# A change to a kernel

A Trainium2 kernel in Tile. Each change is traced through the code before it is run; then its result is given, and at the end why.

## The inputs

From the reference program:

~~~python
D_MODEL = 1024
BATCH = 1
SEQ = 512
DEPTH = 1
GRID_W = 64
NA_HEADS = 8
NA_HEAD_DIM = 64
NA_WIN_H_MAX = 8
NA_WIN_W = 16
NA_WIDTH = NA_HEADS * NA_HEAD_DIM
MLA_HEADS = 8
MLA_Q_RANK = 384
MLA_KV_RANK = 256
MLA_NOPE_DIM = 64
MLA_ROPE_DIM = 32
MLA_V_DIM = 64
MLA_WIDTH = MLA_HEADS * MLA_V_DIM
ROPE_BASE = 10000.0
Q_BLOCK = 128
MIX_WIDTH = NA_WIDTH + MLA_WIDTH
IN_PROJ_WIDTH = 3 * NA_WIDTH + MLA_Q_RANK + MLA_KV_RANK + MLA_ROPE_DIM
PEER_HEADS = 8
PEER_N_KEYS = 128
PEER_N_EXPERTS = PEER_N_KEYS * PEER_N_KEYS
PEER_KEY_DIM = 256
PEER_TOPK = 16
PEER_CHUNK = 128
PLE_DIM = 256
DN_ALPHA = float((2 * DEPTH) ** 0.25)
DN_BETA = float((8 * DEPTH) ** -0.25)
LN_EPS = 1e-5
kernel_name = "hybrid_na_mla_peer_deepnorm_block"
_drawn_inputs = setup_inputs
def setup_inputs(seed: int = 0) -> dict:
    key = jax.random.key(seed)
    ks = jax.random.split(key, 24)
    f32 = jnp.float32
    nrm = lambda k, shape, sc: jax.random.normal(k, shape, f32) * sc
    D = D_MODEL
    qd = MLA_NOPE_DIM + MLA_ROPE_DIM
    return {
        "x": nrm(ks[0], (BATCH, SEQ, D), 1.0),
        "p": nrm(ks[1], (DEPTH, BATCH, SEQ, PLE_DIM), 1.0),
        "emb_ln_g": 1.0 + nrm(ks[2], (D,), 0.02),
        "emb_ln_b": nrm(ks[3], (D,), 0.02),
        "w_in": nrm(ks[4], (DEPTH, D, IN_PROJ_WIDTH), D ** -0.5),
        "mla_q_norm_g": 1.0 + nrm(ks[5], (DEPTH, MLA_Q_RANK), 0.02),
        "mla_kv_norm_g": 1.0 + nrm(ks[6], (DEPTH, MLA_KV_RANK), 0.02),
        "w_uq": nrm(ks[7], (DEPTH, MLA_Q_RANK, MLA_HEADS * qd), MLA_Q_RANK ** -0.5),
        "w_ukv": nrm(ks[8], (DEPTH, MLA_KV_RANK, MLA_HEADS * (MLA_NOPE_DIM + MLA_V_DIM)), MLA_KV_RANK ** -0.5),
        "na_rpb": nrm(ks[9], (DEPTH, NA_HEADS, 2 * NA_WIN_H_MAX - 1, 2 * NA_WIN_W - 1), 0.5),
        "w_o": nrm(ks[10], (DEPTH, MIX_WIDTH, D), MIX_WIDTH ** -0.5 * DN_BETA),
        "ln1_g": 1.0 + nrm(ks[11], (DEPTH, D), 0.02),
        "ln1_b": nrm(ks[12], (DEPTH, D), 0.02),
        "peer_w_q": nrm(ks[13], (DEPTH, D, PEER_HEADS * PEER_KEY_DIM), D ** -0.5),
        "peer_sub_keys": nrm(ks[14], (DEPTH, 2, PEER_N_KEYS, PEER_KEY_DIM // 2), (PEER_KEY_DIM // 2) ** -0.5),
        "peer_u": nrm(ks[15], (DEPTH, PEER_N_EXPERTS, D), D ** -0.5),
        "peer_v": nrm(ks[16], (DEPTH, PEER_N_EXPERTS, D), DN_BETA * PEER_HEADS ** -0.5),
        "ple_w": nrm(ks[17], (DEPTH, PLE_DIM, D), PLE_DIM ** -0.5 * DN_BETA),
        "ple_gate_w": nrm(ks[18], (DEPTH, D, D), D ** -0.5),
        "ple_gate_b": nrm(ks[19], (DEPTH, D), 0.02),
        "ln2_g": 1.0 + nrm(ks[20], (DEPTH, D), 0.02),
        "ln2_b": nrm(ks[21], (DEPTH, D), 0.02),
    }
def setup_inputs(seed=0):
    import zlib
    import numpy as np
    out = dict(_drawn_inputs(seed))
    spreads = {}
    factors = {'mla_q_norm_g': 8.0,
     'mla_kv_norm_g': 8.0,
     'ple_gate_b': 28.182,
     'ln2_g': 8.746,
     'ln2_b': 8.128,
     'na_rpb': 4.672}
    for name, (base, spread) in spreads.items():
        noise = np.random.default_rng([zlib.crc32(name.encode()), seed]).standard_normal(out[name].shape)
        drawn = base * np.exp(spread * noise) if base else spread * noise
        out[name] = __import__('jax').numpy.asarray(drawn.astype(out[name].dtype))
    for name, factor in factors.items():
        out[name] = (out[name] * factor).astype(out[name].dtype)
    return out
~~~

## The kernel

This version passes the check below. Parts that the changes do not touch are left out, as marked.

~~~python
import math
from contextlib import ExitStack
import concourse.bass as bass
import concourse.tile as tile
from concourse import mybir
from concourse._compat import with_exitstack
from concourse.masks import make_identity
F32 = mybir.dt.float32
F32R = mybir.dt.float32r
I32 = mybir.dt.int32
F16 = mybir.dt.float16
U32 = mybir.dt.uint32
AF = mybir.ActivationFunctionType
OP = mybir.AluOpType
AX = mybir.AxisListType
PSUM = bass.MemoryType.PSUM
D = 1024
T = 512
GRID_W = 64
ROWS = 8
HEADS = 8
NK = 128
TOPK = 16
ALPHA = float(2.0 ** 0.25)
EPS = 1e-5
QD = 96
N_G = 128
N_D = T - N_G
N_S = 128
N_U = N_D - N_S
GT = 32
GB = 8
LEAD = 104
# ... lines 34 to 40 stand in the diff
BESIDE = 26
PRE = BESIDE
OWN = 1.2
OWN_G = 0.7
OWN_G_LATE = 4.0
SEAM = 7.0
WAIT = 8.4
OWN_LATE = 10.0
LATE = 0.57
OT = 8
OV = 5
W_SCALE = 32768.0
G_SPLIT = 1.0
OI_ACT = 2
SPLIT_OH, SPLIT_OJ = 1.0, 0.65
NEG = -1e30
NA_KEYS = 256
NA_FROM = (0, 64, 192, 256)
GATS = 8
NO_GATHER = 1
GE_AHEAD = 3
# ... lines 62 to 67 stand in the diff
GAP_SMALL, GAP_EDGE, GAP_SUMS, GAP_ROUTE = 96, 216, 128, 40
ROW_N = [TOPK // (a + 1) for a in range(TOPK)]
ROW_ST = [sum(ROW_N[:a]) for a in range(TOPK)]
N_CAND = sum(ROW_N)
@with_exitstack
def tile_encoder_layer(ctx: ExitStack, tc: tile.TileContext, A: dict, out: bass.AP):
    nc = tc.nc
    fixed = ctx.enter_context(tc.tile_pool(name="fixed", bufs=1))
    small = ctx.enter_context(tc.tile_pool(name="small", bufs=4))
    small.tile([128, GAP_SMALL], F32, name="gap", bufs=1)
    keep = ctx.enter_context(tc.tile_pool(name="keep", bufs=1))
    psH = ctx.enter_context(tc.tile_pool(name="psH", bufs=2, space=PSUM))
    wst = ctx.enter_context(tc.tile_pool(name="wst", bufs=2))
    dram = ctx.enter_context(tc.tile_pool(name="dram", bufs=1, space=bass.MemoryType.DRAM))
    edge = ctx.enter_context(tc.tile_pool(name="edge", bufs=1, side="right"))
    edge.tile([128, GAP_EDGE], F32, name="edge")
    ones = edge.tile([128, 128], F32, name="ones")
    nc.gpsimd.memset(ones, 1.0)
    ple_dram = dram.tile([4, 128, D], F32, name="ple_dram")
    ident = fixed.tile([128, 128], F32, name="ident")
    make_identity(nc, ident)
    def r32(ap):
        return ap.bitcast(F32)
    turned = []
    def split(hi, lo, src, scale=None):
        if scale is None:
            cut = nc.scalar.copy(hi, src), nc.vector.tensor_tensor(lo, src, r32(hi), op=OP.subtract)
            for ins, prev in zip(cut, turned):
                tc.add_manual_dep(ins.ins, prev.ins.name, mybir.DependencyInfo(mybir.DependencyClass.NoSync,
                                                                               mybir.DependencyReason.DATA),
                                  reason="order")
            return cut
        else:
            nc.scalar.mul(hi, src, scale)
            nc.vector.scalar_tensor_tensor(lo, src, scale, r32(hi), op0=OP.mult, op1=OP.subtract)
    def stream(src, shape, scale=None):
        raw = wst.tile([128] + shape, F32, name="raw", bufs=3)
        nc.sync.dma_start(raw, src)
        hi = wst.tile([128] + shape, F32R, name="whi")
        lo = wst.tile([128] + shape, F32R, name="wlo")
        cut = split(hi, lo, raw, scale)
        return (hi, lo, cut[0]) if cut else (hi, lo)
    def mm3(ps, a, b, start, stop):
        nc.tensor.matmul(ps, a[0], b[0], start=start, stop=False)
        nc.tensor.matmul(ps, a[0], b[1], start=False, stop=False)
        nc.tensor.matmul(ps, a[1], b[0], start=False, stop=stop)
    def rsqrt_refine(y, y0, v, t):
        nc.vector.tensor_tensor(t, v, y0, op=OP.mult)
        nc.vector.tensor_tensor(t, t, y0, op=OP.mult)
        nc.vector.tensor_scalar(t, t, -0.5, 1.5, op0=OP.mult, op1=OP.add)
        nc.vector.tensor_tensor(y, t, y0, op=OP.mult)
    def layer_norm(r, g, b, sums=None, scr=None):
        ys = small.tile([128, 8], F32, name="ln_y")
        ve, sd, y0, y, t, ss = (ys[:, i:i + 1] for i in range(6))
        mu = small.tile([128, 2], F32, name="ln_mu")
        if sums is None:
            st = small.tile([128, 2, 6], F32, name="ln_st")
            for i in range(2):
                nc.vector.bn_stats(st[:, i, :], r[:, i * 512:(i + 1) * 512])
            nc.vector.bn_aggr(mu, st)
            nc.vector.tensor_scalar(ve, mu[:, 1:2], EPS, None, op0=OP.add)
            neg = None
        else:
            neg = mu[:, 1:2]
            nc.vector.tensor_tensor(neg, sums[:, 0:1], sums[:, 1:2], op=OP.add)
            nc.vector.tensor_scalar(neg, neg, -1.0 / D, None, op0=OP.mult)
            sq = wst.tile([128, D], F32, name="raw", bufs=3) if scr is None else scr
            nc.scalar.activation(sq, r, AF.Square, bias=neg, accum_out=ss)
            nc.vector.tensor_scalar(ve, ss, 1.0 / D, EPS, op0=OP.mult, op1=OP.add)
        nc.scalar.sqrt(sd, ve)
        nc.vector.reciprocal(y0, sd)
        rsqrt_refine(y, y0, ve, t)
        if neg is None:
            nc.vector.scalar_tensor_tensor(r, r, mu[:, 0:1], g, op0=OP.subtract, op1=OP.mult)
        else:
            nc.vector.scalar_tensor_tensor(r, r, neg, g, op0=OP.add, op1=OP.mult)
        nc.vector.scalar_tensor_tensor(r, r, y, b, op0=OP.mult, op1=OP.add)
    def row_bcast(pool, src, name, bufs=1):
        t = pool.tile([128, D], F32, name=name, bufs=bufs)
        nc.sync.dma_start(t, bass.AP(tensor=src.tensor, offset=src.offset, ap=[[0, 128], [1, D]]))
# ... lines 148 to 152 left out
    at = pA.enter_context(tc.tile_pool(name="at", bufs=1))
    ps6 = pA.enter_context(tc.tile_pool(name="ps6", bufs=2, space=PSUM))
    def ps_tile(name, bufs=2):
# ... lines 156 to 194 left out
    def run_heads(kinds, feeds, at_unit):
# ... lines 196 to 198 left out
        def step():
            while feeds:
                if next(feeds[0][1], feeds) is not feeds:
                    return True
                feeds.pop(0)
            return False
        for i in range(-2, len(ids) + 1):
            if i + 2 < len(ids):
                u = ids[i + 2]
                while feeds and feeds[0][0] <= 4 * u[0] + u[1] and step():
                    pass
                probs[u] = kinds[u[0]][0](*u[1:])
            fed += kinds[ids[max(0, min(i, len(ids) - 1))][0]][3]
            while fed >= 1:
                step()
                fed -= 1
            if 0 <= i < len(ids):
                kd, m, b, hh = ids[i]
                if kd:
                    pts[ids[i]] = transposed([probs.pop(ids[i])], kinds[kd][2])
                elif hh:
                    pts[kd, m, b] = transposed([probs.pop((kd, m, b, x)) for x in range(2)], kinds[kd][2])
            if i >= 2 and i % 2 == 0:
                kd, m, b, _ = ids[i - 1]
                if kd:
                    kinds[kd][1](m, b, [pts.pop((kd, m, b, hh)) for hh in range(2)])
                elif b % 2:
                    kinds[kd][1](m, b, [pts.pop((kd, m, x)) for x in (b - 1, b)])
            if i in at_unit:
                at_unit[i]()
        while step():
            pass
# ... lines 231 to 236 left out
    with tc.tile_pool(name="ln0", bufs=1, reuse_waits="tile") as ln0, \
# ... lines 238 to 240 left out
        def value_weight(kk):
            raw = wst.tile([128, 2, 512], F32, name="raw", bufs=3) if kk < 3 else ln0.tile([128, 2, 512], F32,
                                                                                         name="vraw3")
            nc.sync.dma_start(raw, A["w_in"][kk * 256:(kk + 1) * 256, 1024:1536].rearrange("(k p) n -> p k n", p=128))
            vraw.append(raw)
# ... lines 246 to 268 left out
            ps = ps_tile("mm")
# ... lines 270 to 293 left out
        def norm_end(c):
            mu, ys = stats.pop(c)
# ... lines 296 to 299 left out
        def turn(c):
            out = []
            for g in range(2):
# ... lines 303 to 307 left out
                out.append((hTh[at_g], hTl[at_g], ps.rearrange("p (a b) -> p a b", b=128)))
# ... lines 309 to 393 left out
    def proj_T(ps, w, m=128):
        for _ in proj_steps(ps, w, m):
            pass
# ... lines 397 to 405 left out
    srcs.append(part_src(A["w_uv"], 0, 512, 2))
    for m in range(4):
        if m % 2 == 0:
            srcs.append(part_src(A["w_qr"], m // 2 * 256, 256, 3))
        srcs += [part_src(A["w_qn"], m * 128, 128, 3), part_src(A["w_uk"], m * 128, 128, 2)]
    ready = []
    def next_weight():
        w = ready.pop() if ready else stream(*srcs.pop(0))
        if srcs:
            ready.append(stream(*srcs.pop(0)))
        return w
    def latent_k(i, lat):
# ... lines 418 to 425 left out
        lat.append((cg, sq))
# ... lines 427 to 509 left out
        ps = ps_tile("mm")
# ... lines 511 to 518 left out
    def na_product(m, b, pts):
# ... lines 520 to 529 left out
        if b == 3:
            split(aTh[:, m, :], aTl[:, m, :], na_pv.pop(m))
# ... lines 532 to 562 left out
        px, py = ps_tile("pj"), ps_tile("pj")
# ... lines 564 to 567 left out
        nc.vector.tensor_tensor(py, py, sinT, op=OP.mult)
        nc.vector.tensor_tensor(t1, t1, py, op=OP.add)
# ... lines 570 to 598 left out
    def mla_scores(m, c, par):
        nonlocal n_sc
# ... lines 601 to 613 left out
    def mla_product(m, c, pts):
# ... lines 615 to 621 left out
        if c == 3:
            split(aTh[:, 4 + m, :], aTl[:, 4 + m, :], mla_pv.pop(m))
    def load_w2():
        for kk in range(4):
            raw = wst.tile([128, 2, 512], F32, name="raw", bufs=3)
            nc.sync.dma_start(raw, A["w_o"][kk * 256:(kk + 1) * 256, 512:1024].rearrange("(k p) n -> p k n", p=128))
            split(late_tiles["w2h"][:, 2 * kk:2 * kk + 2], late_tiles["w2l"][:, 2 * kk:2 * kk + 2], raw)
# ... lines 629 to 639 left out
    with tc.manual_schedule(engines={nc.tensor.engine}):
        lat_k = []
        for part in (latent_k(0, lat_k), latent_k(1, lat_k), na_proj(0)):
            for _ in part:
                pass
        norm = latent_k_norm(lat_k)
        next(norm)
        for _ in rope_key():
            pass
        next(norm)
# ... lines 650 to 655 left out
    ops = [ps_tile("mm"), ps_tile("mm"), ps_tile("pj"), ps_tile("pj")]
# ... lines 657 to 668 left out
    praw = wst.tile([128, 2, T], F32, name="raw", bufs=3)
# ... lines 670 to 683 left out
        ps = ps_tile("mm")
        for k in range(2):
            mm3(ps, (pTh[:, k, cs], pTl[:, k, cs]), (ple_w[0][:, k], ple_w[1][:, k]), k == 0, k == 1)
        pl = aw.tile([128, 512], F32, name="p_exp", bufs=4)
        nc.scalar.copy(pl, ps)
        nc.sync.dma_start(ple_dram[c, :, 512:1024], pl)
    p3.close()
    pA.close()
    NGC, NDC = N_G // 128, N_D // 128
    NTG = N_D // GT
    ts = slice(T - N_U, T)
    u_rows, v_rows = A["u_rows"], A["v_rows"]
    ge_dram = dram.tile([SPILL, 128, N_U], F32, name="ge_dram")
    g_dram = dram.tile([NTG, 128, 128 * GT], F32, name="g_dram")
    pB = ctx.enter_context(tc.tile_pool(name="pB", bufs=1, reuse_waits="tile"))
    base = [pB.tile([128, D], F32, name=f"base_{c}") if c < NGC else h[c] for c in range(4)]
    g_sel = pB.tile([128, NGC, 128], F32, name="g_sel")
    i_sel = pB.tile([128, NGC, 128], I32, name="i_sel")
    hdot = pB.tile([128, NGC, 128], F32, name="hdot")
    pB.tile([128, GAP_SUMS], F32, name="gap")
    ge_t = {}
    def expert_in(i):
        ps = psH.tile([128, 512], F32, name="hp")
        u = stream(A["uT"][i], [8, 128])
        turned[:] = u[2:]
        for k in range(8):
            mm3(ps[:, :N_U], (u[0][:, k], u[1][:, k]), (hTh[:, k, ts], hTl[:, k, ts]), k == 0, k == 7)
        ge = pB.tile([128, N_U], F32, name="ge", bufs=GES)
        nc.scalar.activation(ge, ps[:, :N_U], AF.Gelu)
        if i < SPILL:
            nc.sync.dma_start(ge_dram[i], ge)
        else:
            ge_t[i] = ge
    pX = ctx.enter_context(tc.tile_pool(name="pX", bufs=1, reuse_waits="tile"))
    pK = ctx.enter_context(tc.tile_pool(name="pK", bufs=1, reuse_waits="tile"))
    pW = ctx.enter_context(tc.tile_pool(name="pW", bufs=1, reuse_waits="tile"))
    whole = pW.tile([128, 8, N_U], F32, name="whole")
    pR = ExitStack()
    rt = pR.enter_context(tc.tile_pool(name="rt", bufs=1, reuse_waits="tile"))
    ps6 = pR.enter_context(tc.tile_pool(name="ps6b", bufs=2, space=PSUM, reuse_waits="tile"))
    v_all = rt.tile([128, 4, 8, 2, 16], F32, name="v_all")
    i_all = rt.tile([128, 4, 8, 2, 16], U32, name="i_all")
    rt.tile([128, GAP_ROUTE], F32, name="gap")
    iota_i = rt.tile([128, 128], I32, name="e1")
    nc.gpsimd.iota(iota_i, pattern=[[1, 128]], base=0, channel_multiplier=0)
    iota = edge.tile([128, 128], F32, name="iota")
    nc.vector.tensor_copy(iota, iota_i)
    start_c = rt.tile([128, 16, 8], F16, name="start_c")
    dst_c = rt.tile([128, 16, 8], F16, name="dst_c")
    count_c = rt.tile([128, 16, 8], F16, name="count_c")
    for a in range(16):
        nc.gpsimd.memset(start_c[:, a], float(ROW_ST[a]))
        nc.gpsimd.memset(dst_c[:, a], float(ROW_ST[a] - (ROW_ST[a - 1] if a else 0)))
        nc.gpsimd.memset(count_c[:, a], float(a))
    def top16(vals, idx, src, tmp):
        nc.vector.max(vals[:, 0:8], src)
        nc.vector.max_index(idx[:, 0:8], vals[:, 0:8], src)
        nc.vector.match_replace(tmp, vals[:, 0:8], src, LOW)
        nc.vector.max(vals[:, 8:16], tmp)
        nc.vector.max_index(idx[:, 8:16], vals[:, 8:16], tmp)
    rw = pR.enter_context(tc.tile_pool(name="rw", bufs=1, reuse_waits="tile"))
    h_s = rw.tile([128, D], F32, name="h_s")
    gb = rw.tile([128, D], F32, name="gb")
    for k in range(8):
        nc.gpsimd.tensor_tensor(whole[:, k, :], r32(hTh[:, k, ts]), r32(hTl[:, k, ts]), op=OP.add)
    pQ = ExitStack()
    rq = pQ.enter_context(tc.tile_pool(name="rq", bufs=1, reuse_waits="tile"))
    skT = rq.tile([128, 2, 128], F32, name="skT")
    rq.tile([128, 128], F32, name="tk_t", bufs=2)
    nc.sync.dma_start(skT, A["skT"])
    def sub_scores(g, ps):
        qT = rq.tile([128, 512], F32, name="q_t", bufs=2)
        nc.scalar.copy(qT, ps)
        pt = ps_tile("tr")
        for c in range(4):
            nc.tensor.matmul(pt[:, c * 128:(c + 1) * 128], qT[:, c * 128:(c + 1) * 128], skT[:, g % 2, :],
                             start=True, stop=True)
        s = rq.tile([128, 4, 128], F32, name="sc", bufs=3)
        nc.scalar.copy(s, pt.rearrange("p (c k) -> p c k", c=4))
        for c in range(4):
            tmp = rq.tile([128, 128], F32, name="tk_t", bufs=2)
            top16(v_all[:, c, g // 2, g % 2], i_all[:, c, g // 2, g % 2], s[:, c, :], tmp)
    pb = ExitStack()
# ... lines 767 to 783 stand in the diff
    for g in range(16):
        if g == 6:
            tc.keep_in_program_order(nc.sync.dma_start(gb, bass.AP(
                tensor=A["gate_b"].tensor, offset=A["gate_b"].offset, ap=[[0, 128], [1, D]])))
            nc.sync.dma_start(h_s, h[NGC])
        if g == 1:
            turned.extend(end_of_norm)
        w = stream(A["w_q"][:, g * 128:(g + 1) * 128].rearrange("(k p) n -> p k n", p=128), [8, 128])
        turned.clear()
        if g:
            i, t = next(homes)
            early[i] = t
            tc.keep_in_program_order(nc.sync.dma_start(t, A["uT"][i]))
        ps = ps_tile("mm", 4)
        if g < 2:
            first.append((w, ps))
            if g == 0:
                continue
            for lo in (0, 256):
                for w, ps in first:
                    for k in range(8):
                        mm3(ps[:, lo:lo + 256], (w[0][:, k], w[1][:, k]),
                            (hTh[:, k, lo:lo + 256], hTl[:, k, lo:lo + 256]), k == 0, k == 7)
            for j, (w, ps) in enumerate(first):
                sub_scores(j, ps)
            continue
        for k in range(8):
            mm3(ps, (w[0][:, k], w[1][:, k]), (hTh[:, k, :], hTl[:, k, :]), k == 0, k == 7)
        sub_scores(g, ps)
    pQ.close()
    rg = pR.enter_context(tc.tile_pool(name="rg", bufs=1, reuse_waits="tile"))
    rs = pR.enter_context(tc.tile_pool(name="rs", bufs=1, reuse_waits="tile"))
    def route(c, res):
        v = v_all[:, c]
        cand = rt.tile([128, 8, N_CAND], F32, name="cand")
        def v1(a, na, n):
            return v[:, :, 0, a:a + na].unsqueeze(3).to_broadcast([128, 8, na, n])
        def v2(na, n):
            return v[:, :, 1, 0:n].unsqueeze(2).to_broadcast([128, 8, na, n])
        a = 0
        while a < 16:
            na = sum(1 for x in ROW_N if x == ROW_N[a])
            n = ROW_N[a]
            o = cand[:, :, ROW_ST[a]:ROW_ST[a] + na * n].rearrange("p h (a n) -> p h a n", n=n)
            nc.vector.tensor_tensor(o, v1(a, na, n), v2(na, n), op=OP.add)
            a += na
        yield 1.3
        cv = rt.tile([128, 8, 16], F32, name="cv")
        ci = rt.tile([128, 8, 16], U32, name="ci")
        for hd in range(8):
            tmp = rt.tile([128, N_CAND], F32, name="tk_t2")
            top16(cv[:, hd], ci[:, hd], cand[:, hd, :], tmp)
            yield 0.8
        own = "s" if c == NGC else ""
        gw = g_sel[:, c, :] if c < NGC else rt.tile([128, 128], F32, name="gw" + own)
        g3 = gw.rearrange("p (h k) -> p h k", k=16)
        nc.vector.tensor_tensor(g3, cv, cv[:, :, 0:1].to_broadcast([128, 8, 16]), op=OP.subtract)
        at_c = rt.tile([128, 16, 8], F16, name="at_c")
        nc.vector.tensor_copy(at_c.rearrange("p k h -> p h k"), ci)
        ix = rt.tile([128, 2, 16, 8], F16, name="ix16")
        nc.vector.tensor_copy(ix.rearrange("p s k h -> p h s k"), i_all[:, c])
        d1 = rt.tile([128, 16, 8], F16, name="d1")
        nc.vector.tensor_copy(d1[:, 0], ix[:, 0, 0])
        nc.vector.tensor_tensor(d1[:, 1:16], ix[:, 0, 1:16], ix[:, 0, 0:15], op=OP.subtract)
        wide = [128, 16, 16, 8]
        def by_row(x):
            return x.unsqueeze(2).to_broadcast(wide)
        def by_pick(x):
            return x.unsqueeze(1).to_broadcast(wide)
        def row_sum(m, x, out):
            p = bt.tile(wide, F16, name="oh_j")
            nc.vector.tensor_tensor(p, m, by_row(x), op=OP.mult)
            n = 8
            while n > 1:
                nc.vector.tensor_tensor(p[:, 0:n], p[:, 0:n], p[:, n:2 * n], op=OP.add)
                n //= 2
            nc.vector.tensor_tensor(out, p[:, 0], p[:, 1], op=OP.add)
        gone(3)
        m = bt.tile(wide, F16, name="oh_i")
        nc.vector.tensor_tensor(m, by_pick(at_c), by_row(start_c), op=OP.is_ge)
        yield 2.4
        e1 = rt.tile([128, 128], F32, name="e1" + own)
        gone(4)
        row_sum(m, d1, e1.rearrange("p (h k) -> p k h", k=16))
        yield 2.4
        nc.scalar.activation(gw, gw, AF.Exp)
        first_c = rt.tile([128, 16, 8], F16, name="first_c")
        gone(5)
        row_sum(m, dst_c, first_c)
        yield 2.4
        nc.vector.tensor_tensor(at_c, at_c, first_c, op=OP.subtract)
        gone(6)
        m = bt.tile(wide, F16, name="oh_i")
        nc.vector.tensor_tensor(m, by_pick(at_c), by_row(count_c), op=OP.is_equal)
        gs = rt.tile([128, 16], F32, name="gs")[:, 0:8]
        nc.vector.reduce_sum(gs, g3, axis=AX.X)
        nc.vector.reciprocal(gs, gs)
        nc.vector.tensor_tensor(g3, g3, gs.unsqueeze(2).to_broadcast([128, 8, 16]), op=OP.mult)
        yield 2.0
        e2 = rt.tile([128, 128], F32, name="e2" + own)
        row_sum(m, ix[:, 1], e2.rearrange("p (h k) -> p k h", k=16))
        if c < NGC:
            nc.vector.scalar_tensor_tensor(i_sel[:, c, :], e1, 128.0, e2, op0=OP.mult, op1=OP.add)
        res.extend((e1, e2, gw))
        yield 2.5
    due = AHEAD
    nst = 0
    def run_pe(amount):
        nonlocal due
        due += amount * PACE
        while due > 0:
            done = next(pe_work, 1e9)
            due -= done
        if due < -1e6:
            due = 0.0
    def build_g_split(c, e1, e2, gw):
        nonlocal due, nst
        ps = ps_tile("tr")
        for i, x in enumerate((e1, e2, gw)):
            nc.tensor.transpose(ps[:, i * 128:(i + 1) * 128], x, ident)
        due -= 0.35
        yield None
        e32 = bt.tile([128, 3, 128], F32, name="eT", bufs=1)
        ne = e32[:, 2]
        eT = e32[:, 0:2].rearrange("p a b -> p (a b)").bitcast(F16).rearrange("p (x g s t) -> p x g s t", x=2, s=2, t=OT)
        keys, wt = eT[:, 0], eT[:, 1]
        pairs = bt.tile([128, 128, 2], F16, name="ne", bufs=1)
        nc.vector.tensor_copy(keys.rearrange("p g s t -> p s g t"),
                              ps[:, 0:256].rearrange("p (s g t) -> p s g t", s=2, t=OT))
        w = ps[:, 256:384].rearrange("p (g t) -> p g t", t=OT)
        nc.scalar.mul(wt[:, :, 0], w, W_SCALE)
        nc.scalar.mul(ne, ps[:, 0:128], -1.0)
        nc.vector.tensor_copy(pairs, iota.unsqueeze(2).to_broadcast([128, 128, 2]))
        nc.vector.scalar_tensor_tensor(wt[:, :, 1], w, W_SCALE, wt[:, :, 0], op0=OP.mult, op1=OP.subtract)
        yield 1.2
        np_ = OT // 2
        def products(q, oh, oj):
            out = []
            for r in range(OT // 4):
                ps = ps_tile("tr")
                for i in range(4):
                    a, b = divmod(4 * r + i, 2)
                    for part in range(2):
                        nc.tensor.matmul(ps[:, i * 128:(i + 1) * 128], oj[:, part, a, :, b], oh[:, a, :, b],
                                         start=(part == 0), stop=(part == 1))
                out.append(ps)
            return out
# ... lines 931 to 937 stand in the diff
                x = OT * q % GT + 4 * r
                nc.scalar.mul(stage[:, :, x:x + 4], ps.rearrange("p (t i) -> p i t", t=4), 1.0 / W_SCALE)
            if (q + 1) * OT % GT == 0:
                g = (c - NGC) * (128 // GT) + q * OT // GT
                nc.scalar.dma_start(g_dram[g], stage.rearrange("p i t -> p (i t)"))
        stage = None
        ahead = None
        wide = [128, 2 * np_, 128, 2]
        for q in range(128 // OT):
            oh = bt.tile(wide, F16, name="oh_i")
            by_v = [128, 2 * np_ - OI_ACT, 128, 2]
            nc.vector.tensor_tensor(oh[:, OI_ACT:], pairs.unsqueeze(1).to_broadcast(by_v),
                                    keys[:, q].rearrange("p s (a b) -> p (s a) b", b=2)[:, OI_ACT:].unsqueeze(2)
                                    .to_broadcast(by_v), op=OP.is_equal)
            for i in range(2 * OI_ACT):
                nc.scalar.activation(oh[:, i // 2, :, i % 2], iota, AF.Abs, bias=ne[:, OT * q + i:OT * q + i + 1])
            nc.scalar.activation(oh[:, 0:OI_ACT], oh[:, 0:OI_ACT], AF.Relu, bias=1.0, scale=-1.0)
            if ahead:
                sums = products(*ahead)
                due -= G_SPLIT
            yield SPLIT_OH
            oj = bt.tile([128, 2, np_, 128, 2], F16, name="oh_j")
            for part in range(2):
                nc.vector.tensor_tensor(oj[:, part], oh[:, np_:],
                                        wt[:, q, part].rearrange("p (a b) -> p a b", b=2).unsqueeze(2)
                                        .to_broadcast([128, np_, 128, 2]), op=OP.mult)
                if part == 0:
                    yield SPLIT_OJ
            if ahead:
                leave(ahead[0], sums)
            ahead = (q, oh, oj)
            yield SPLIT_OJ
        sums = products(*ahead)
        due -= G_SPLIT
        yield 0.3
        leave(ahead[0], sums)
    def build_g(c, e1, e2, gw, first):
        nonlocal due, nst
        ps = ps_tile("tr")
        for i, x in enumerate((e1, e2, gw)):
            nc.tensor.transpose(ps[:, i * 128:(i + 1) * 128], x, ident)
        due -= 0.35
        yield None
        eT = bt.tile([128, 3, 128], F32, name="eT", bufs=1)
        nc.vector.tensor_copy(eT, ps[:, 0:384].rearrange("p (a b) -> p a b", b=128))
        yield 0.6
        ne = bt.tile([128, 128], F32, name="ne", bufs=1)
        nc.scalar.mul(ne, ps[:, 0:128], -1.0)
        def products(q, oi, oj):
            out = []
            for r in range(OT // 4):
                ps = ps_tile("tr")
                for i in range(4):
                    nc.tensor.matmul(ps[:, i * 128:(i + 1) * 128], oj[:, 4 * r + i, :], oi[:, 4 * r + i, :],
                                     start=True, stop=True)
                out.append(ps)
            return out
# ... lines 995 to 1001 stand in the diff
                x = OT * q % GT + 4 * r
                nc.scalar.copy(stage[:, :, x:x + 4], ps.rearrange("p (t i) -> p i t", t=4))
            if (q + 1) * OT % GT == 0:
                g = (c - NGC) * (128 // GT) + q * OT // GT
                if c == NGC:
                    nc.scalar.copy(first_g[:, g], stage[:, SPILL:SPILL + GB, :])
                nc.scalar.dma_start(g_dram[g], stage.rearrange("p i t -> p (i t)"))
        stage = None
        ahead = None
        for q in range(128 // OT):
            t0 = OT * q
            oi = bt.tile([128, OT, 128], F32, name="oh_i")
            nc.vector.tensor_tensor(oi[:, 0:first], iota.unsqueeze(1).to_broadcast([128, first, 128]),
                                    eT[:, 0, t0:t0 + first].unsqueeze(2).to_broadcast([128, first, 128]),
                                    op=OP.is_equal)
            for i in range(first, OT):
                nc.scalar.activation(oi[:, i], iota, AF.Abs, bias=ne[:, t0 + i:t0 + i + 1])
            nc.scalar.activation(oi[:, first:OT], oi[:, first:OT], AF.Relu, bias=1.0, scale=-1.0)
            if ahead:
                sums = products(*ahead)
                due -= 1.8
            yield 0.15 * first
            oj = bt.tile([128, OT, 128], F32, name="oh_j")
            for i in range(OT):
                nc.vector.tensor_scalar(oj[:, i], iota, eT[:, 1, t0 + i:t0 + i + 1], eT[:, 2, t0 + i:t0 + i + 1],
                                        op0=OP.is_equal, op1=OP.mult)
                if i == OT // 2 - 1:
                    yield 0.257 * OT / 2
            if ahead:
                leave(ahead[0], sums)
            ahead = (q, oi, oj)
            yield 0.257 * OT / 2
        sums = products(*ahead)
        due -= 1.8
        yield 0.3
        leave(ahead[0], sums)
    def rows(ix, x, dots, ks):
        for k in ks:
            u = (rg if k % 5 == 2 else wst).tile([128, D], F32, name=("whi", "wlo", "row", "whi", "wlo")[k % 5], bufs=1 if k % 5 == 2 else 2)
            nc.gpsimd.indirect_dma_start(out=u[:], out_offset=None, in_=u_rows,
                                         in_offset=bass.IndirectOffsetOnAxis(ap=ix[:, k:k + 1], axis=0))
            nc.vector.tensor_tensor_reduce(u, u, x, op0=OP.mult, op1=OP.add, accum_out=dots[:, k:k + 1], scale=1.0,
                                           scalar=0.0)
            yield 1.17
    def own_rows(e1, e2, gw):
        ix = rs.tile([128, 128], I32, name="s_ix")
        nc.vector.scalar_tensor_tensor(ix, e1, 128.0, e2, op0=OP.mult, op1=OP.add)
        dots = rs.tile([128, 128], F32, name="s_dot")
        yield 0.4
        yield from rows(ix, h_s, dots, range(128))
        nc.scalar.activation(dots, dots, AF.Gelu)
        yield 0.0
        nc.vector.tensor_tensor(gw, gw, dots, op=OP.mult)
    v_cut = {}
    def beside():
        nonlocal due
        raw = []
        for k, x in enumerate(rows(i_sel[:, 0, :], h[0], hdot[:, 0, :], range(BESIDE))):
            if k == BESIDE - 12:
                due -= SEAM
            if k in (BESIDE - 12, BESIDE - 5):
                n = len(raw)
                raw.append(rw.tile([128, D], F32, name="h_s" if n else "gb"))
                nc.sync.dma_start(raw[n], v_rows[(SPILL + n) * 128:(SPILL + n + 1) * 128, :])
            yield x
        for n in range(2):
            hi = wst.tile([128, D], F32R, name="whi")
            lo = wst.tile([128, D], F32R, name="wlo")
            split(hi, lo, raw[n])
            v_cut[n] = hi, lo
            yield 1.2
# ... lines 1073 to 1098 stand in the diff
        if 0 <= k < KEPT_K:
            if k % 2 == 0:
                name = ("g_raw", "g_raw", "g_hi", "g_lo")[k // 2]
                kept.append(pK.tile([128, 2, N_U], F32, name=name, bufs=2 if k < 4 else 1))
            ge = kept[k // 2][:, k % 2]
        else:
            ge = pB.tile([128, N_U], F32, name="ge", bufs=GES)
        nc.scalar.activation(ge, ps[:, :N_U], AF.Gelu)
        if i < SPILL:
            nc.scalar.dma_start(ge_dram[i], ge)
        else:
            ge_t[i] = ge
    last = []
    def lead_block():
        fill()
        if not raws:
            return
        nonlocal u_done
        i, raw = raws.pop(0)
        ps = psH.tile([128, 512], F32, name="hp") if gating else ps_tile("mm", 4)
        for k in range(8):
            nc.tensor.matmul(ps[:, :N_U], raw[:, k], whole[:, k, :], start=(k == 0), stop=(k == 7))
            if k == 3 and last:
                leave_u(*last.pop())
            if k % 2 and tasks:
                tasks.pop(0)()
# ... lines 1125 to 1130 stand in the diff
            f()
            due += share * PACE
        return task
    def nothing():
        pass
    def gate_raw(j):
        raw = pK.tile([128, 512], F32, name="g_raw", bufs=2)
        k = j % 8
        nc.sync.dma_start(raw, A["gate_w"][k * 128:(k + 1) * 128, j // 8 * 512:(j // 8 + 1) * 512])
        return raw
    def gate_cut(raw):
        hi = pK.tile([128, 512], F32R, name="g_hi")
        lo = pK.tile([128, 512], F32R, name="g_lo")
# ... lines 1144 to 1150 stand in the diff
        def begin(c):
            nc.vector.tensor_tensor(gps[c], gps[c], gb[:, hs], op=OP.add)
        def middle(c):
            nc.scalar.activation(gps[c], gps[c], AF.Tanh, scale=0.5)
        def end(c):
            z = gps[c]
            nc.vector.scalar_tensor_tensor(z, z, 1.0, pl[:, c], op0=OP.add, op1=OP.mult)
            nc.vector.scalar_tensor_tensor(base[c][:, hs], h[c][:, hs], ALPHA, z, op0=OP.mult, op1=OP.add)
        for c in range(4):
            load(c)
        for c in range(7):
            if c < 4:
                tasks.append(on_vector(0.6, lambda c=c: begin(c)))
            if 1 <= c < 5:
                tasks.append(lambda c=c: middle(c - 1))
            if c >= 3:
# ... lines 1167 to 1178 stand in the diff
                    tasks.pop(0)()
                gps = [ps_tile("mm", 4) for _ in range(4)]
            k = j % 8
            for c in range(4):
                cs = slice(c * 128, (c + 1) * 128)
                mm3(gps[c], (hTh[:, k, cs], hTl[:, k, cs]), w, k == 0, k == 7)
                yield PRODUCT_G
            if j + 1 < 16:
                w, cut = gate_cut(graw.pop(0))
                if j + 2 < 16:
                    graw.append(gate_raw(j + 2))
                tasks[0:0] = [cut[0], nothing, cut[1]]
            if k == 7:
                gate_end(gps, slice(j // 8 * 512, j // 8 * 512 + 512))
                yield from lead_block()
                yield from lead_block()
            yield from lead_block()
        while tasks:
            yield from lead_block()
        gating = False
        while True:
            n = len(raws)
            yield from lead_block()
            if not n and not raws:
                break
        while tasks:
            tasks.pop(0)()
        if last:
            leave_u(*last.pop())
    pe_work = gate_and_leads()
    own, own_due = None, 0.0
    def run(steps, share=0.0, n=2):
        nonlocal own_due
        for amount in steps:
            if amount is None:
                for _ in range(n if own else 0):
                    run_pe(next(own, 0.0))
                continue
            run_pe(amount)
            own_due += amount * share
            while own and own_due > 0:
                x = next(own, None)
                if x is None or not x:
                    own_due = -1e9
                    break
                run_pe(x)
                own_due -= x
    with tc.manual_schedule(engines={nc.vector.engine, nc.scalar.engine, nc.tensor.engine, nc.sync.engine,
                                     nc.gpsimd.engine}):
        fill()
        held = []
        run(route(NGC, held))
        own = own_rows(*held)
        run_pe(next(own))
        own_due = -OWN_LATE
        for c in range(NGC + 1, 4):
            res = []
            if c > NGC + 1:
                run(route(0, []), OWN)
            run(route(c, res), OWN)
            if c > NGC + 1:
                run_pe(WAIT)
            run(build_g_split(c, *res), OWN)
        own_due = 1e9
        run([0.0], 1.0)
        side = beside()
        run_pe(next(side))
        for _ in own:
            pass
        own = None
        run_pe(LAG)
        first_g = pX.tile([128, NTG, GB, GT], F32, name="gt1")
        nc.sync.dma_start(first_g[:, 128 // GT:].rearrange("p g i t -> p g (i t)"),
                          g_dram[128 // GT:, :, SPILL * GT:(SPILL + GB) * GT].rearrange("g p x -> p g x"))
        build = build_g(NGC, *held, OV)
        next(build)
        run_pe(next(side))
        own = side
        own_due = -OWN_G_LATE
        run(build, OWN_G)
# ... lines 1259 to 1262 left out
    pV = ctx.enter_context(tc.tile_pool(name="pV", bufs=1, side="right", reuse_waits="tile"))
    def load_g(n, q, t, opens):
        i = order[n]
        if opens:
            if n // GB % 2 == 0:
                t = pX.tile([128, NTG, GB, GT], F32, name="gt1")
# ... lines 1269 to 1274 left out
    def block_of_u(n):
        i = n - KEPT + LEAD
        return i if LEAD <= i < 128 else None
    def in_wst(n):
        return n % 2 and KEPT + 128 - LEAD < n < 124
    def load_v(n):
        raw = wst.tile([128, D], F32, name="raw", bufs=3) if in_wst(n) else pV.tile([128, D], F32, name="v_raw", bufs=3)
        nc.sync.dma_start(raw, v_rows[order[n] * 128:(order[n] + 1) * 128, :])
        return raw
# ... lines 1284 to 1323 left out
    with tc.manual_schedule(engines={nc.vector.engine, nc.scalar.engine, nc.tensor.engine, nc.sync.engine,
                                     nc.gpsimd.engine}):
        gating = True
        gt_next = first_g
        v_next = {n: load_v(n) for n in (2, 3, 4)}
        for _ in pe_work:
            pass
    done, spent = PRE, 0
    with tc.manual_schedule(engines={nc.vector.engine, nc.sync.engine}):
        for n, i in enumerate(order):
            if n % GB == 0:
                gt = gt_next
            if n < 128 - GB:
                for q in range(4):
                    if n % GB == (GB // 2 - 1 + q if n < KEPT + 128 - LEAD + 4 else GB - 2 + q // 2):
                        gt_next = load_g(n // GB * GB + GB, 3 - q if n < GB else q, gt_next, q == 0)
            if n not in v_cut:
                raw = v_next.pop(n, None) or load_v(n)
# ... lines 1342 to 1345 left out
            elif n in (124, 125):
                vh = wst.tile([128, D], F32R, name="whi")
                vl = wst.tile([128, D], F32R, name="wlo")
                a2 = wst.tile([128, 2, N_D], F32R, name="raw", bufs=3)
                ah, al = a2[:, 0], a2[:, 1]
            else:
                if in_wst(n):
                    vh = wst.tile([128, D], F32R, name="whi")
                    vl = wst.tile([128, D], F32R, name="wlo")
# ... lines 1355 to 1363 left out
            ge = ge_t.pop(i)
# ... lines 1365 to 1367 left out
            if n not in v_cut:
                split(vh, vl, raw)
            turned.clear()
            cut = split(ah.rearrange("p (g t) -> p g t", t=GT), al.rearrange("p (g t) -> p g t", t=GT), a)
            turned.append(cut[0])
            late.append((n, ah, al, vh, vl))
# ... lines 1374 to 1382 left out
            upto = min(len(steps), PRE + math.ceil((len(steps) - PRE) * spent / (128 - (1 - LATE) * LEAD - 3 - NO_GATHER)))
# ... lines 1384 to 1403 left out
def _layout(inputs):
    import numpy as np
    I = {k: np.asarray(v) for k, v in inputs.items()}
    perm = np.arange(T).reshape(ROWS, GRID_W).T.reshape(-1)
    A = {}
# ... lines 1409 to 1411 left out
        A[n] = I[n]
    for n in ("ln1_g", "ln1_b", "ln2_g", "ln2_b"):
        A[n] = I[n][0]
# ... lines 1415 to 1458 left out
    A["uT"] = I["peer_u"][0].reshape(128, 128, 8, 128).transpose(0, 3, 2, 1)
# ... lines 1460 to 1466 left out
    A, perm = _layout(inputs)
# ... lines 1468 to 1480 left out
~~~

## The check

Each version is built for the chip and then run in the instruction-level simulator with its race detector on. The run must end, and the outputs must be finite and agree with the reference within bounds. A version can fail by a data race, a semaphore race, a deadlock, NaN or inf, wrong values, a read of memory that it has not written, or a refusal by the build. The simulator fills memory that was never written with NaN and refuses most reads of bytes that still belong to an earlier tile. Tile gives a tile its slot at its first write; tiles of one tag take their slots in the order in which the code first writes them, while other ready work may be reordered; a deadlock over slots is found when the kernel is built.

## Change 1, to the kernel above

~~~diff
--- before.py
+++ after.py
@@ -34,7 +34,7 @@
 SPILL = 88
 KEPT = 12
 KEPT_K = 8
-FIRST = 8
+FIRST = 40
 PACE = 1.1
 AHEAD = 14.0
 LAG = 6.0
@@ -62,6 +62,7 @@
 GES = 8
 RAWS = 4
 EARLY = 15
+LAST_IN = {"gt1": 44, "bs0": 22, "bs1": 27}
 LOW = -3.0e38
 FEED_NA = 3.1
 FEED_LAT = 1.1
@@ -767,17 +768,21 @@
     bt = pb.enter_context(tc.tile_pool(name="bt", bufs=2, side="right", reuse_waits="tile"))
     bs = [pb.enter_context(tc.tile_pool(name=f"bs{x}", bufs=1, side="right", reuse_waits="tile")) for x in range(2)]
     early, u_done = {}, 0
+    idle, home_of, last_in = {n: [] for n in LAST_IN}, {}, {}
     def early_homes():
         t = pX.tile([128, 3, 8, 128], F32, name="gt1")
         for i in range(3):
+            home_of[i] = "gt1", t[:, i]
             yield i, t[:, i]
         for x in range(2):
             t = bs[x].tile([128, 4, 8, 128], F32, name="g_st")
             for i in range(4):
+                home_of[7 + 4 * x + i] = f"bs{x}", t[:, i]
                 yield 7 + 4 * x + i, t[:, i]
         for i, name in ((3, "oh_i"), (6, "oh_i"), (4, "oh_j"), (5, "oh_j")):
             yield i, bt.tile([128, 8, 128], F32, name=name)
     def gone(i):
+        i = last_in.get(i, i)
         assert u_done > i, "the tile still holds a block of U"
     homes = early_homes()
     first = []
@@ -931,7 +936,7 @@
         def leave(q, sums):
             nonlocal stage, nst
             if q * OT % GT == 0:
-                gone(7 + 4 * min(nst, 1) + 3)
+                gone(f"bs{nst % 2}")
                 stage = bs[nst % 2].tile([128, 128, GT], F32, name="g_st")
                 nst += 1
             for r, ps in enumerate(sums):
@@ -995,7 +1000,7 @@
         def leave(q, sums):
             nonlocal stage, nst
             if q * OT % GT == 0:
-                gone(7 + 4 * min(nst, 1) + 3)
+                gone(f"bs{nst % 2}")
                 stage = bs[nst % 2].tile([128, 128, GT], F32, name="g_st")
                 nst += 1
             for r, ps in enumerate(sums):
@@ -1073,26 +1078,38 @@
     PRODUCT_U, PRODUCT_G = 0.49 * N_U / 288, 0.69
     raws = []
     tasks = []
-    gating = True
-    loaded = 0
+    gating = False
+    loaded = rings = 0
     def load_u():
-        nonlocal loaded
-        if loaded in early:
-            raws.append((loaded, early[loaded]))
-            loaded += 1
-        elif loaded < LEAD:
-            if loaded % RAWS == RAWS - 1:
-                raw = rg.tile([128, 8, 128], F32, name="raw_u")
+        nonlocal loaded, rings
+        i = loaded
+        if i in early:
+            raw = early[i]
+            if i in home_of:
+                last_in[home_of[i][0]] = i
+        else:
+            name = next((n for n in idle if idle[n] and i <= LAST_IN[n]), None)
+            if name:
+                raw = idle[name].pop(0)
+                home_of[i] = name, raw
+                last_in[name] = i
             else:
-                raw = wst.tile([128, 8, 128], F32, name="raw", bufs=3)
-            raws.append((loaded, raw))
-            ins = nc.sync.dma_start(raw, A["uT"][loaded])
-            if loaded == EARLY:
+                if sum(r[0] not in home_of and r[0] not in early for r in raws) == RAWS:
+                    return False
+                if rings % RAWS == RAWS - 1:
+                    raw = rg.tile([128, 8, 128], F32, name="raw_u")
+                else:
+                    raw = wst.tile([128, 8, 128], F32, name="raw", bufs=3)
+                rings += 1
+            ins = nc.sync.dma_start(raw, A["uT"][i])
+            if i == EARLY:
                 tc.keep_in_program_order(ins)
-            loaded += 1
+        raws.append((i, raw))
+        loaded += 1
+        return True
     def fill():
-        while sum(r[0] not in early for r in raws) < RAWS and loaded < LEAD:
-            load_u()
+        while loaded < LEAD and load_u():
+            pass
     kept = []
     def leave_u(i, ps):
         k = i - SPILL
@@ -1125,6 +1142,9 @@
             yield PRODUCT_U
         last.append((i, ps))
         u_done = i + 1
+        if i in home_of:
+            name, t = home_of[i]
+            idle[name].append(t)
     def on_vector(share, f):
         def task():
             nonlocal due
@@ -1144,7 +1164,7 @@
         return (hi, lo), [lambda: nc.scalar.copy(hi, raw),
                           on_vector(0.6, lambda: nc.vector.tensor_tensor(lo, raw, r32(hi), op=OP.subtract))]
     def gate_end(gps, hs):
-        gone(2)
+        gone("gt1")
         pl = pX.tile([128, 4, 512], F32, name="gt1")
         def load(c):
             nc.sync.dma_start(pl[:, c], ple_dram[c, :, hs])
@@ -1167,12 +1187,14 @@
                 tasks.append(on_vector(1.2, lambda c=c: end(c - 3)))
     def gate_and_leads():
         nonlocal gating
-        graw = [gate_raw(0), gate_raw(1)]
         for n in range(FIRST):
+            if n == FIRST - 4:
+                graw = [gate_raw(0), gate_raw(1)]
             if n == FIRST - 2:
                 w, cut = gate_cut(graw.pop(0))
                 tasks.extend([cut[0], nothing, cut[1]])
             yield from lead_block()
+        gating = True
         for j in range(16):
             if j % 8 == 0:
                 while tasks:
~~~

### Trace

1. The diff, in order.
- FIRST 8 -> 40: lead blocks issued before the gate products.
- LAST_IN: last U block allowed to enter `gt1`, `bs0`, `bs1`.
- `idle`, `home_of`, `last_in`; `gone` maps a home name to its last block.
- Both `leave` functions: `gone(f"bs{nst % 2}")`.
- `gating = False` initially; `load_u` may reload idle homes, and otherwise alternates `raw` and `raw_u`, four outstanding.
- `lead_block` returns a home to `idle`.
- `gate_end`: `gone("gt1")`.
- `gate_and_leads`: `gate_raw` moves to n = 36, and `gating = True` comes after 40 blocks. PSUM tag of the first leads: `hp` -> `mm`.

2. Ring loads. Do three `raw` buffers and one `raw_u` hold four outstanding blocks? `rings % RAWS == RAWS - 1` sends every fourth ring load to `raw_u`, and the count excludes blocks in `early` or `home_of`. Blocks are consumed in load order. A ring load of i cannot be in `home_of`, since that key is set only on the home path and in `early_homes`, whose blocks are in `early`. The constraint is kept.

3. Reloaded homes. Block 0 goes to `gt1`; after its eight matmuls `idle["gt1"]` receives `t[:, 0]`. A later `dma_start(raw, A["uT"][i])` writes the same slice of a live tile after traced readers, so the access history gives the WAR wait. Shape [128,8,128] F32 matches `uT[i]`. `raws.append` follows the DMA, so the matmul reads bytes that are written. Closed.

4. Can the assertion in `gone` fire? N_U = 256, so PRODUCT_U = 0.436 and a block costs 3.48. The budget starts at 14. `route(1)` yields 19.4, `own_rows` 0.4. `route(2)` yields 19.4, with own share 1.2*19.4 - 10 = about 13.3. The split build reaches `leave(0)` after about 5.15*2.2 = 11.3, plus two own steps of 1.17. The sum is about 66, times 1.1 plus 14, less 1.35, is about 85, giving u_done about 24. `bs0` needs above 22. `leave(4)` comes about 5 blocks later, near 29; `bs1` needs above 26. In `route(1)`, `gone(3)` comes after 7.7 units: (14 + 8.5)/3.48 gives 6 or 7. Each later `gone` of 4, 5 and 6 adds 2.64 of budget, which keeps ahead. These close, though with small margins for `bs0` and `bs1`.

5. `gone("gt1")`: at j = 7 the leads done are 40 plus one for each of j = 0..6, so u_done = 47, above 44. A block above 44 never enters `gt1`. Closed.

6. `graw` is defined at n = 36 and popped at n = 38. `g_raw` then has one further tile in flight, with bufs=2. The three tasks added at n = 38 pop in block 38 at k = 1, 3 and 5. So at j = 0 `tasks` is empty and w is (hi_0, lo_0). Closed.

7. PSUM at the seam. The line is `psH.tile(... "hp") if gating else ps_tile("mm", 4)`. With `gating` False during n = 0..39, block 39 writes an `mm` tile and ends with `last.append((39, ps))`. Its reader, the Gelu in `leave_u`, is not yet traced; it comes in the next `lead_block` at `k == 3 and last`. Then `gating = True`, and j = 0 runs `gps = [ps_tile("mm", 4) for _ in range(4)]`. Four gate tiles plus block 39 make five live tiles on four slots. The Trainium skill's PSUM page gives eight 2 KiB banks per partition; psH 2, `tr` 2 and `mm` 4 use them all, so no fifth is available.

8. Does that only delay the tensor queue? Blocks 36 to 38 are released by their Gelus, so gps[0..2] get slots. The first matmul of gps[3] needs block 39's slot, hence Gelu(39). That Gelu needs only PSUM data and a `ge` slot, so alone it could run on ScalarE while TensorE waits. The question is what precedes it on ScalarE.

9. Trace order at j = 0: mm3 on gps[0], gps[1], gps[2], gps[3], all reading w = (hi_0, lo_0). Then `w, cut = gate_cut(...)` makes hi_1, and `tasks[0:0] = [cut[0], nothing, cut[1]]`. Then `lead_block` for block 40:
- k = 0 and 1: matmuls; at k = 1 `tasks.pop(0)()` issues cut[0], `nc.scalar.copy(hi, raw)` into hi_1.
- k = 3: `leave_u(39, ps)` issues Gelu(39), then the `nothing` task.
So on ScalarE copy(hi_1) comes before Gelu(39).

10. What does copy(hi_1) need? `hi = pK.tile([128, 512], F32R, name="g_hi")` with pool pK bufs=1, so hi_1 takes hi_0's only slot once every reader of hi_0 is done. The last reader is mm3(gps[3]) at j = 0. The chain is: mm3(gps[3]) waits for Gelu(39) to free the bank; Gelu(39) stands behind copy(hi_1); copy(hi_1) waits for mm3(gps[3]) to free `g_hi`.

11. Can reordering break the ring? `tc.manual_schedule` names scalar, tensor, vector, sync and gpsimd, and pe_work is driven wholly within such blocks, so the written order holds on each engine. The skill's PSUM page also has ScalarE's queue as strict FIFO. Is `last` emptied before j = 0? `while tasks` pops tasks only, and the `if last` drain stands at the very end. Could `lead_block` 39 return early? LEAD is 104 and `fill()` loads ahead, so `raws` is not empty. The cycle stands.

12. Did the old order have this ring? There `gating` was True from the start, so block 7's tile was an `hp` tile in psH, apart from the four gate tiles. At j = 8 the pending lead is again an `hp` tile, and `while tasks` issues the reads of the old gps. Only the new seam at j = 0 has five `mm` tiles.

13. Weighing: loads, homes and assertions close; the assertions for `bs0` and `bs1` leave a small chance of a refusal from the estimate. The slot cycle at j = 0 holds on every schedule and should be found when slots are assigned in the build. The forecast is a deadlock among gps[3], the `g_hi` copy and Gelu(39).

Verdict before the run: it deadlocks (chance of passing: 4 in 100).

### Result

The version deadlocked.

~~~text
DeadlockException: Deadlock detected!
Tile g_raw_5746 (needed by I-5747, InstDMACopy from kernel.py::1159) is waiting for a slot of tag 'g_raw' (without tag= or offset=, a tile's tag is its name) of pool 'pK' (bufs=2); all of that tag's slots are held by g_raw_5431, g_raw_5646.
Tile mm_5620 (needed by I-5636, InstMatmult from kernel.py::112) is waiting for a slot of tag 'mm' (without tag= or offset=, a tile's tag is its name) of pool 'ps6b' (bufs=4); all of that tag's slots are held by mm_5566, mm_5617, mm_5618, mm_5619.
Tile wlo_5847 (needed by I-5850, InstDMACopy from kernel.py::1046) is waiting for a slot of tag 'wlo' (without tag= or offset=, a tile's tag is its name) of pool 'wst' (bufs=2); all of that tag's slots are held by wlo_5697, wlo_5759.
Tile g_hi_5644 (needed by I-5651, InstTensorCopy from kernel.py::1164) is waiting for a slot of tag 'g_hi' (without tag= or offset=, a tile's tag is its name) of pool 'pK' (bufs=1); all of that tag's slots are held by g_hi_5511.
If the tiles on a line above must be live at the same time, raise bufs= for their tag or give some of them another tag.
  line 1496, in kernel: with tile.TileContext(nc) as tc:
~~~

## Trying a fix

Steps 7 to 10 found this fault. mm_5620 is gps[3]; mm_5566 is block 39, mm_5617 to mm_5619 are gps[0..2]. g_hi_5644 is hi_1, waiting on hi_0, g_hi_5511. The g_raw and wlo lines likely follow from it. Block 39 must use `hp`.

~~~diff
--- before.py
+++ after.py
@@ -1194,6 +1194,7 @@
                 w, cut = gate_cut(graw.pop(0))
                 tasks.extend([cut[0], nothing, cut[1]])
+            if n == FIRST - 1:
+                gating = True
             yield from lead_block()
-        gating = True
         for j in range(16):
             if j % 8 == 0:
~~~

Block 39 now takes an `hp` tile, and Gelu(38) is issued inside it, so every older `mm` tile has its reader in the code before gps[0..3]. Blocks 40 and 41 alternate on the two `hp` slots as later leads already do. No budget or block count moves, so the assertions that tracing already passed stay passed. What remains is a second slot ring or a race over the reloaded homes, hidden by this deadlock; both look unlikely. Chance of passing: 84 in 100.

The patched version passed the check.

The run bears out the cause. The patch cures the fault for the check; the patched version was not run on a chip. It keeps the forty lead blocks and the home reloads, and gives up one `mm` lead: block 39 shares the two `hp` slots. "Block 39 must use `hp`" is too strong: `leave_u(*last.pop())` before `gating = True` would write its Gelu ahead of the copy, a place no run tested.

## Why change 1 failed

The rule comes from the message and the code: a slot is freed only after its tile's last reader, so when a product waits for that slot, a reader written behind an instruction on the reader's own engine that needs that product closes a ring, which `tc.manual_schedule` keeps.

On a chip. The build stops while the instructions are being ordered, so no program exists and nothing reaches a chip.

The trace in hindsight. The forecast was right, and steps 7 to 10 decided it. The recount agrees: 8 × 0.436 = 3.48 per block, 19.4 per `route`, 47 blocks at j = 7. The doubt of step 4 about `bs0` and `bs1` is settled, because the error arises on leaving TileContext, after every `gone` assertion had been evaluated. Step 3's reloaded homes are settled for the simulator only by the patched version, which keeps them.

To carry over. When a change moves the point at which a loop switches the tag of its tiles, count the tiles still awaiting their reader across the switch, and check whether that reader is written behind an instruction on its own engine that needs the blocked products.
